# A change to a kernel

A Trainium2 kernel in Tile. Each change is traced through the code before it is run; then its result is given, and at the end why.

## The inputs

From the reference program:

~~~python
D_MODEL = 1024
BATCH = 1
SEQ = 256
DEPTH = 1
HEAD_DIM = 64
CONV_WIDTH = D_MODEL // 4
RET_WIDTH = D_MODEL // 4
ATT_WIDTH = D_MODEL // 2
MIX_WIDTH = CONV_WIDTH + RET_WIDTH + ATT_WIDTH
RET_HEADS = RET_WIDTH // HEAD_DIM
ATT_HEADS = ATT_WIDTH // HEAD_DIM
CONV_K = 31
RET_CHUNK = 128
MOBA_BLOCK = 256
MOBA_TOPK = 3
Q_CHUNK = 32
RMS_EPS = 1e-6
LN_EPS = 1e-5
NEG = -1e30
IN_SIZES = (CONV_WIDTH, CONV_WIDTH, CONV_WIDTH,
            RET_WIDTH, RET_WIDTH, RET_WIDTH, RET_WIDTH,
            ATT_WIDTH, ATT_WIDTH, ATT_WIDTH, ATT_WIDTH)
IN_WIDTH = sum(IN_SIZES)
SPLIT_POINTS = tuple(int(s) for s in np.cumsum(IN_SIZES)[:-1])
kernel_name = "hymba_conv_retention_moba_hybrid"
_drawn_inputs = setup_inputs
def setup_inputs(seed: int = 0) -> dict:
    key = jax.random.key(seed)
    ks = jax.random.split(key, 12)
    f32 = jnp.float32
    x = jax.random.normal(ks[0], (BATCH, SEQ, D_MODEL), f32)
    norm_g = 1.0 + 0.05 * jax.random.normal(ks[1], (DEPTH, D_MODEL), f32)
    w_in = jax.random.normal(ks[2], (DEPTH, D_MODEL, IN_WIDTH), f32) * D_MODEL ** -0.5
    conv_w = jax.random.normal(ks[3], (DEPTH, CONV_K, CONV_WIDTH), f32) * CONV_K ** -0.5
    conv_b = 0.02 * jax.random.normal(ks[4], (DEPTH, CONV_WIDTH), f32)
    conv_ln_g = 1.0 + 0.05 * jax.random.normal(ks[5], (DEPTH, CONV_WIDTH), f32)
    conv_ln_b = 0.02 * jax.random.normal(ks[6], (DEPTH, CONV_WIDTH), f32)
    conv_pw_w = jax.random.normal(ks[7], (DEPTH, CONV_WIDTH, CONV_WIDTH), f32) * CONV_WIDTH ** -0.5
    conv_pw_b = 0.02 * jax.random.normal(ks[8], (DEPTH, CONV_WIDTH), f32)
    w_out = jax.random.normal(ks[9], (DEPTH, MIX_WIDTH, D_MODEL), f32) * MIX_WIDTH ** -0.5
    final_g = 1.0 + 0.05 * jax.random.normal(ks[10], (D_MODEL,), f32)
    return {"x": x, "norm_g": norm_g, "w_in": w_in, "conv_w": conv_w, "conv_b": conv_b,
            "conv_ln_g": conv_ln_g, "conv_ln_b": conv_ln_b, "conv_pw_w": conv_pw_w,
            "conv_pw_b": conv_pw_b, "w_out": w_out, "final_g": final_g}
def setup_inputs(seed=0):
    import zlib
    import numpy as np
    out = dict(_drawn_inputs(seed))
    spreads = {}
    factors = {'conv_b': 8.0, 'conv_ln_g': 5.448, 'conv_ln_b': 8.0, 'conv_pw_b': 8.0}
    for name, (base, spread) in spreads.items():
        noise = np.random.default_rng([zlib.crc32(name.encode()), seed]).standard_normal(out[name].shape)
        drawn = base * np.exp(spread * noise) if base else spread * noise
        out[name] = __import__('jax').numpy.asarray(drawn.astype(out[name].dtype))
    for name, factor in factors.items():
        out[name] = (out[name] * factor).astype(out[name].dtype)
    return out
~~~

## The kernel

This version passes the check below.

~~~python
from contextlib import ExitStack
import numpy as np
import concourse.bass as bass
import concourse.tile as tile
from concourse import mybir
from concourse.masks import make_identity
from concourse._compat import with_exitstack
F32 = mybir.dt.float32
BF16 = mybir.dt.bfloat16
F32R = mybir.dt.float32r
AF = mybir.ActivationFunctionType
ALU = mybir.AluOpType
PSUM = bass.MemoryType.PSUM
P = 128
SEQ = 256
D = 1024
KC = D // P
HD = 64
TAPS = 31
RET_HEADS = 4
ATT_HEADS = 8
GW = 512
WARM = 8
RAW, PARTS = 7, 8
SPLIT_AHEAD, LOAD_AHEAD = 4, 6
ON_DVE = set(range(11))
A_VAL, A_GLU, A_GATE, R_Q, R_K, R_V, R_GATE, M_Q, M_K, M_V, M_GATE = (
    0, 256, 512, 768, 1024, 1280, 1536, 1792, 2304, 2816, 3328)
FIRST = [(A_VAL, P), (A_GLU, P), (A_VAL + P, P), (A_GLU + P, P), (R_V, 256), (R_GATE, 256)]
STEPS = ["rq0", "rk0", "rq1", "rk1", "ag0", "ag1"] + [f"mv{i}" for i in range(4)] + \
    [f"mg{i}" for i in range(4)] + ["mq0", "pw"] + [f"{a}{i}" for i in range(4) for a in ("mq", "mk")][1:]
SLOT = {"rq": R_Q, "rk": R_K, "ag": A_GATE, "mg": M_GATE, "mq": M_Q, "mk": M_K}
ROW = {"mv": M_V}
CH = 32
FILL = {"rq0": 4, "rk0": 5, "rq1": 4, "rk1": 4, "ag0": 4, "ag1": 5, "mv0": 5, "mv1": 5, "mv2": 5, "mv3": 5, "mg0": 5,
        "mg1": 5, "mg2": 6}
@with_exitstack
def hybrid(ctx: ExitStack, tc: tile.TileContext, xt, xn, wi, wo, taps, pw, fg, dec, bias, out):
    nc = tc.nc
    const = ctx.enter_context(tc.tile_pool(name="const", bufs=1))
    rawp = ctx.enter_context(tc.tile_pool(name="rawp", bufs=RAW))
    hlp = ctx.enter_context(tc.tile_pool(name="hlp", bufs=PARTS))
    work = ctx.enter_context(tc.tile_pool(name="work", bufs=2))
    psum = ctx.enter_context(tc.tile_pool(name="psum", bufs=6, space=PSUM))
    accp = ctx.enter_context(tc.tile_pool(name="accp", bufs=2, space=PSUM))
    ctx.enter_context(tc.manual_schedule())
    def bank(name):
        return psum.tile([P, 512], F32, name=name, tag="ps")
    def side(name):
        return accp.tile([P, 512], F32, name=name, tag="acc")
    w_of = lambda n: nc.const_aps.tensor(1.0, [P, n], BF16)
    p_warm = side("p_warm")
    for _ in range(WARM):
        nc.tensor.matmul(p_warm, w_of(P), w_of(512), start=True, stop=True)
    tiny = const.tile([P, 2], F32, name="tiny")
    nc.gpsimd.memset(tiny, 0.0)
    nc.scalar.activation(tiny[:, 1:2], tiny[:, 0:1], AF.Sigmoid)
    mhalf = const.tile([P, 8], F32, name="mhalf")
    nc.gpsimd.memset(mhalf, -0.5)
    ident = const.tile([P, P], F32, name="ident")
    make_identity(nc, ident)
    u = const.tile([P, 2, TAPS - 1 + SEQ], F32, name="u")
    nc.gpsimd.memset(u[:, :, :TAPS - 1], 0.0)
    units = []
    for k in range(KC):
        for i in range(2 if k < 2 else 1):
            n = GW if k < 2 else 2 * GW
            units.append((wi, k * 2 * GW + i * GW, n, f"g{k}_{i}"))
    ROWS = len(units)
    at_step, off = {}, KC * 2 * GW
    for name in STEPS:
        at_step[name] = len(units)
        if name == "pw":
            units.append((pw, 0, 512, name))
        else:
            units.append((wi, off, 2 * GW, name))
            off += 2 * GW
    WO = len(units)
    units += [(wo, h * KC * GW + 2 * i * GW, 2 * GW, f"o{h}_{i}") for i in range(4) for h in range(2)]
    raws, parts = {}, {}
    def load(j):
        src, off, n, name = units[j]
        raws[j] = rawp.tile([P, 1024], F32, name="raw_" + name, tag="raw")[:, :n]
        nc.sync.dma_start(out=raws[j], in_=src[:, off:off + n])
    def high(j):
        n, name = units[j][2:]
        hi = hlp.tile([P, 1024], F32R, name="hi_" + name, tag="hi")[:, :n]
        lo = hlp.tile([P, 1024], F32R, name="lo_" + name, tag="lo")[:, :n]
        nc.scalar.copy(out=hi, in_=raws[j])
        parts[j] = hi, lo
    def low(j):
        hi, lo = parts[j]
        eng = nc.vector if j in ON_DVE else nc.gpsimd
        eng.tensor_tensor(out=lo, in0=raws.pop(j), in1=hi.bitcast(F32), op=ALU.subtract)
    at = {"load": 0, "split": 0}
    def ahead(j):
        while at["load"] < min(len(units), j + LOAD_AHEAD + 1) or at["split"] < min(len(units), j + SPLIT_AHEAD + 1):
            if at["split"] < min(at["load"], j + SPLIT_AHEAD + 1) and at["load"] - at["split"] >= RAW - 1 or \
                    at["load"] >= min(len(units), j + LOAD_AHEAD + 1):
                high(at["split"])
                low(at["split"])
                at["split"] += 1
            else:
                load(at["load"])
                extra.get(at["load"], lambda: None)()
                at["load"] += 1
    xt_sb = const.tile([P, CH + KC * SEQ], F32, name="xt_sb", tag="xt_dec")
    xh = const.tile([P, KC, SEQ], F32R, name="xh")
    xl = const.tile([P, KC, SEQ], F32R, name="xl")
    xn_sb = const.tile([P, 2, D], F32, name="xn_sb")
    ch = const.tile([P, CH], F32, name="ch")
    cb = [ch[:, 8 + c:9 + c] for c in range(2)]
    lng = [ch[:, 10 + c:11 + c] for c in range(2)]
    lnb = [ch[:, 12 + c:13 + c] for c in range(2)]
    pwb = [ch[:, 14 + c:15 + c] for c in range(2)]
    tp = const.tile([P, 2, TAPS], F32, name="tp")
    dec_sb = const.tile([P, RET_HEADS, 384], F32, name="dec_sb", tag="xt_dec")
    bias_sb = {0: const.tile([P, 4, 384], F32, name="bias0")}
    fg_sb = const.tile([P, D], F32, name="fg_sb")
    def load_x(k):
        a, b = (0 if k == 0 else CH + k * SEQ), CH + (k + 1) * SEQ
        nc.sync.dma_start(out=xt_sb[:, a:b], in_=xt[:, a:b])
    def load_fg():
        nc.sync.dma_start(out=fg_sb, in_=bass.AP(tensor=fg.tensor, offset=fg.offset, ap=[[0, P], [1, D]]))
    def load_bias(i):
        if i:
            bias_sb[i] = const.tile([P, 4, 384], F32, name="bias1", tag="xt_dec")
        nc.sync.dma_start(out=bias_sb[i], in_=bias[:, 4 * i:4 * i + 4])
    extra = {ROWS + 1: lambda: nc.sync.dma_start(out=tp, in_=taps),
             ROWS + 3: lambda: nc.sync.dma_start(out=dec_sb, in_=dec),
             ROWS + 9: lambda: load_bias(0),
             ROWS + 13: lambda: load_bias(1),
             WO + 7: load_fg}
    def x_chunk(k):
        src, g = xt_sb[:, CH + k * SEQ:CH + (k + 1) * SEQ], xt_sb[:, k:k + 1]
        if k == 0:
            nc.vector.tensor_scalar(xh[:, k], src, g, None, op0=ALU.mult)
        else:
            nc.scalar.activation(xh[:, k], src, AF.Copy, scale=g)
        nc.vector.scalar_tensor_tensor(xl[:, k], src, g, xh[:, k].bitcast(F32), op0=ALU.mult, op1=ALU.subtract)
    def rsqrt(dst, src, n, mul, add):
        t = work.tile([P, 8], F32, name="rs_t", tag="rs_t")[:, :n]
        nc.vector.tensor_scalar(t, src, mul, add, op0=ALU.mult, op1=ALU.add)
        nc.gpsimd.tensor_tensor(out=dst, in0=t, in1=mhalf[:, :n], op=ALU.pow)
    ss = const.tile([P, 2], F32, name="ss")
    rstd = const.tile([P, 2], F32, name="rstd")
    rb_sb = const.tile([P, SEQ], F32, name="rb_sb")
    def square(b):
        junk = work.tile([P, D], BF16, name="junk", tag="junk", bufs=1)
        nc.scalar.activation(junk, xn_sb[:, b], AF.Square, accum_out=ss[:, b:b + 1])
    def mm3(p, lh, ll, rh, rl, first, last):
        nc.tensor.matmul(p, lh, rh, start=first, stop=False)
        nc.tensor.matmul(p, ll, rh, start=False, stop=False)
        return nc.tensor.matmul(p, lh, rl, start=False, stop=last)
    pa = [bank(f"p_a{i}")[:, :SEQ] for i in range(4)]
    pv = [bank("p_rv0"), side("p_rv1")]
    def first_block(k, pieces):
        for w, part in ((0, 0), (0, 1), (1, 0)):
            for i, hi, lo in pieces:
                wt, xs = lo if w else hi, xl if part else xh
                flags = dict(start=(k == 0 and w == 0 and part == 0), stop=(k == KC - 1 and w == 1))
                if i == 0:
                    for c in range(4):
                        nc.tensor.matmul(pa[c], wt[:, c * P:(c + 1) * P], xs[:, k], **flags)
                else:
                    for b in range(2):
                        nc.tensor.matmul(pv[b], xs[:, k, b * P:(b + 1) * P], wt, **flags)
    j = 0
    load_x(0)
    for k in range(KC):
        mine = [j, j + 1] if k < 2 else [j]
        for m in mine:
            load(m)
        if k < KC - 1:
            load_x(k + 1)
        if k in (3, 5):
            nc.sync.dma_start(out=xn_sb[:, k // 4], in_=xn[:, k // 4])
        high(mine[0])
        x_chunk(k)
        low(mine[0])
        for m in mine[1:]:
            high(m)
            low(m)
        if k in (5, 6):
            square(k - 5)
        if k == 6:
            rsqrt(rstd, ss, 2, 1.0 / D, 1e-6)
        if k < 2:
            for i, m in enumerate(mine):
                first_block(k, [(i, *parts.pop(m))])
        else:
            hi, lo = parts.pop(j)
            first_block(k, [(i, hi[:, i * GW:(i + 1) * GW], lo[:, i * GW:(i + 1) * GW]) for i in range(2)])
        j += len(mine)
    nc.vector.tensor_copy(out=ch, in_=xt_sb[:, :CH])
    at["load"] = at["split"] = ROWS
    ahead(ROWS - 1)
    rb = side("p_rb")
    for b in range(2):
        nc.tensor.matmul(rb[:, b * P:(b + 1) * P], rstd[:, b:b + 1].to_broadcast([P, P]), ident, start=True, stop=True)
    nc.scalar.copy(out=rb_sb, in_=rb[:, :SEQ])
    mv = const.tile([P, 2, 512], F32, name="mv")
    mgate = const.tile([P, 4, SEQ], F32, name="mgate")
    rv = const.tile([P, 2, 256], F32, name="rv")
    rgate = const.tile([P, 2, 256], F32, name="rgate")
    def slot(name, between):
        hi, lo = parts.pop(at_step[name])
        p = bank("p_" + name)[:, :SEQ]
        for k in range(KC):
            s = slice(k * P, (k + 1) * P)
            nc.tensor.matmul(p, hi[:, s], xh[:, k], start=(k == 0), stop=False)
            nc.tensor.matmul(p, hi[:, s], xl[:, k], start=False, stop=False)
        for f in between:
            f()
        for k in range(KC):
            s = slice(k * P, (k + 1) * P)
            nc.tensor.matmul(p, lo[:, s], xh[:, k], start=False, stop=(k == KC - 1))
        return p
    row_banks = {}
    def row(name, between):
        hi, lo = parts.pop(at_step[name])
        g, i = name[:2], int(name[2])
        if i == 0:
            row_banks[g] = [bank(f"p_{g}{b}") for b in range(2)]
        for w in range(2):
            if w:
                for f in between:
                    f()
            for k in (2 * i, 2 * i + 1):
                s = slice((k % 2) * GW, (k % 2 + 1) * GW)
                for part in range(2 - w):
                    for b in range(2):
                        nc.tensor.matmul(row_banks[g][b], (xl if part else xh)[:, k, b * P:(b + 1) * P],
                                         (lo if w else hi)[:, s], start=(k == 0 and w == 0 and part == 0),
                                         stop=(k == KC - 1 and w == 1))
        return row_banks[g]
    def scaled(dst, p):
        nc.vector.tensor_tensor(out=dst, in0=p, in1=rb_sb, op=ALU.mult)
    yh = const.tile([P, KC, SEQ], F32R, name="yh")
    yl = const.tile([P, KC, SEQ], F32R, name="yl")
    def put_y(c, src):
        nc.scalar.copy(out=yh[:, c], in_=src)
        nc.vector.tensor_tensor(out=yl[:, c], in0=src, in1=yh[:, c].bitcast(F32), op=ALU.subtract)
    agate = const.tile([P, 2, SEQ], F32, name="agate")
    sh = const.tile([P, 2, SEQ], F32R, name="sh")
    sll = const.tile([P, 2, SEQ], F32R, name="sll")
    acc = [const.tile([P, SEQ], F32, name=f"acc{c}") for c in range(2)]
    sums = [side(f"sums{c}")[:, :SEQ] for c in range(2)]
    todo = [(c, t) for t in range(TAPS) for c in range(2)]
    def glu(c, val, gl):
        sg = work.tile([P, SEQ], F32, name="sg", tag="sg", bufs=1)
        scaled(sg, gl)
        nc.scalar.activation(sg, sg, AF.Sigmoid)
        scaled(val, val)
        nc.vector.tensor_tensor(out=u[:, c, TAPS - 1:], in0=val, in1=sg, op=ALU.mult)
    def fill(n):
        for c, t in todo[:n]:
            w = tp[:, c, t:t + 1]
            if t == 0:
                nc.vector.tensor_scalar(sums[c], u[:, c, :SEQ], w, cb[c], op0=ALU.mult, op1=ALU.add)
            else:
                to = acc if t == TAPS - 1 else sums
                nc.vector.scalar_tensor_tensor(to[c], u[:, c, t:t + SEQ], w, sums[c],
                                               op0=ALU.mult, op1=ALU.add)
        del todo[:n]
    yn = const.tile([P, 2, 256], F32, name="yn")
    def conv_norm():
        for b in range(2):
            p = bank(f"p_ln{b}")
            for c in range(2):
                nc.tensor.transpose(p[:, c * P:(c + 1) * P], acc[c][:, b * P:(b + 1) * P], ident)
            s6 = work.tile([P, 6], F32, name="ln_s", tag="ln_s")
            mvv = work.tile([P, 2], F32, name="ln_mv", tag="ln_mv")
            rs = work.tile([P, 1], F32, name="ln_r", tag="ln_r")
            nc.vector.bn_stats(out=s6, in_=p[:, :256])
            nc.vector.bn_aggr(out=mvv, in_=s6)
            rsqrt(rs, mvv[:, 1:2], 1, 1.0, 1e-5)
            norms.append((b, p, mvv, rs))
    norms = []
    def conv_scale():
        for b, p, mvv, rs in norms:
            nc.vector.tensor_scalar(yn[:, b], p[:, :256], mvv[:, 0:1], rs, op0=ALU.subtract, op1=ALU.mult)
    def conv_back():
        for c in range(2):
            p = bank(f"p_z{c}")[:, :SEQ]
            for b in range(2):
                nc.tensor.transpose(p[:, b * P:(b + 1) * P], yn[:, b, c * P:(c + 1) * P], ident)
            nc.scalar.activation(sh[:, c], p, AF.Silu, bias=lnb[c], scale=lng[c])
            nc.scalar.activation(p, p, AF.Silu, bias=lnb[c], scale=lng[c])
            nc.vector.tensor_tensor(out=sll[:, c], in0=p, in1=sh[:, c].bitcast(F32), op=ALU.subtract)
    def conv_point():
        pwh, pwl = parts.pop(at_step["pw"])
        for c in range(2):
            p = bank(f"p_pw{c}")[:, :SEQ]
            for k in range(2):
                s = slice(k * 256 + c * P, k * 256 + (c + 1) * P)
                mm3(p, pwh[:, s], pwl[:, s], sh[:, k], sll[:, k], k == 0, k == 1)
            nc.vector.scalar_tensor_tensor(p, p, pwb[c], agate[:, c], op0=ALU.add, op1=ALU.mult)
            put_y(c, p)
    rq, rk, st = {}, {}, {}
    def heads(p, name):
        t = work.tile([P, SEQ], F32, name=name, tag=name)
        scaled(t, p)
        return t
    def ret_scores(c):
        ps = [bank(f"p_st{2 * c + a}") for a in range(2)]
        for lhs, rhs, o, n in ((slice(0, P), slice(0, SEQ), 0, 256), (slice(P, SEQ), slice(P, SEQ), 256, P)):
            for a in range(2):
                r = slice(HD * a, HD * (a + 1))
                nc.tensor.matmul(ps[a][:, o:o + n], rk[c][r, lhs], rq[c][r, rhs], start=True, stop=True)
        for a in range(2):
            h = 2 * c + a
            st[h] = work.tile([P, 384], F32, name=f"st{h}", tag="st", bufs=4)
            nc.vector.tensor_tensor(out=st[h], in0=ps[a][:, :384], in1=dec_sb[:, h], op=ALU.mult)
    yr = const.tile([P, 2, 256], F32, name="yr")
    rets = []
    def ret_values():
        for b in range(2):
            p = bank(f"p_ro{b}")
            for h in range(RET_HEADS):
                hs = slice(h * HD, (h + 1) * HD)
                nc.tensor.matmul(p[:, hs], st[h][:, b * P:(b + 1) * P], rv[:, 0, hs], start=True, stop=(b == 0))
                if b:
                    nc.tensor.matmul(p[:, hs], st[h][:, SEQ:], rv[:, 1, hs], start=False, stop=True)
            mv_ = work.tile([P, RET_HEADS, 2], F32, name="gn_mv", tag="gn_mv")
            s6 = {}
            for h in range(RET_HEADS):
                hs = slice(h * HD, (h + 1) * HD)
                s6[h] = work.tile([P, 6], F32, name="gn_s", tag="gn_s", bufs=4)
                nc.vector.bn_stats(out=s6[h], in_=p[:, hs])
            for h in range(RET_HEADS):
                nc.vector.bn_aggr(out=mv_[:, h], in_=s6[h])
            rs = work.tile([P, RET_HEADS], F32, name="gn_r", tag="gn_r")
            rsqrt(rs, mv_[:, :, 1], RET_HEADS, 1.0, 1e-5)
            g3 = rgate[:, b].rearrange("p (h d) -> p h d", d=HD)
            nc.gpsimd.tensor_tensor(out=g3, in0=g3, in1=rs[:, :, None].to_broadcast([P, RET_HEADS, HD]), op=ALU.mult)
            p3 = p[:, :256].rearrange("p (h d) -> p h d", d=HD)
            nc.vector.tensor_tensor(out=p3, in0=p3, in1=mv_[:, :, 0:1].to_broadcast([P, RET_HEADS, HD]),
                                    op=ALU.subtract)
            rets.append(p)
    def ret_back():
        for b, p in enumerate(rets):
            nc.vector.tensor_tensor(out=yr[:, b], in0=p[:, :256], in1=rgate[:, b], op=ALU.mult)
        for c in range(2):
            p = bank(f"p_yr{c}")[:, :SEQ]
            for b in range(2):
                nc.tensor.transpose(p[:, b * P:(b + 1) * P], yr[:, b, c * P:(c + 1) * P], ident)
            put_y(2 + c, p)
    mq, mk, pt, pr = {}, {}, {}, {}
    def scores(hp):
        ps = [bank(f"p_sc{hp}{a}") for a in range(2)]
        for lhs, n, o in ((slice(P, 256), 256, 0), (slice(0, P), P, 256)):
            for a in range(2):
                r = slice(HD * a, HD * (a + 1))
                nc.tensor.matmul(ps[a][:, o:o + n], mq[hp][r, lhs], mk[hp][r, :n], start=True, stop=True)
        soft = []
        for a in range(2):
            h = 2 * hp + a
            pr[h] = work.tile([P, 384], F32, name="pr", tag="st", bufs=4)
            mn = work.tile([P, 2], F32, name="mn", tag="mn", bufs=4)
            sm = work.tile([P, 2], F32, name="sm", tag="sm", bufs=4)
            halves = ((1, slice(0, 256)), (0, slice(256, 384)))
            for b, s in halves:
                nc.vector.tensor_tensor_reduce(ps[a][:, s], ps[a][:, s], bias_sb[h // 4][:, h % 4, s], -0.125, 3.0e38,
                                               ALU.add, ALU.min, mn[:, b:b + 1])
                nc.scalar.activation(ps[a][:, s], ps[a][:, s], AF.Exp, bias=mn[:, b:b + 1], scale=-1.0,
                                     accum_out=sm[:, b:b + 1])
            soft.append((pr[h], ps[a], sm, halves))
        for p, e, sm, halves in soft:
            ri = work.tile([P, 2], F32, name="ri", tag="ri", bufs=4)
            nc.vector.reciprocal(ri, sm)
            for b, s in halves:
                nc.vector.tensor_scalar(p[:, s], e[:, s], ri[:, b:b + 1], None, op0=ALU.mult)
    def turn(hp):
        for a in range(2):
            h = 2 * hp + a
            p = bank(f"p_pt{h}")
            for o, s in ((0, 256), (P, 0), (256, P)):
                nc.tensor.transpose(p[:, o:o + P], pr[h][:, s:s + P], ident)
            pt[h] = work.tile([P, 384], F32, name="pt", tag="pt", bufs=3)
            (nc.scalar.copy if a else nc.vector.tensor_copy)(out=pt[h], in_=p[:, :384])
    def values(hp):
        p = bank(f"p_o{hp}")[:, :SEQ]
        for part in range(2):
            for a in range(2):
                h = 2 * hp + a
                hs, r = slice(h * HD, (h + 1) * HD), slice(HD * a, HD * (a + 1))
                if part == 0:
                    nc.tensor.matmul(p[r], mv[:, 0, hs], pt[h][:, :256], start=True, stop=False)
                else:
                    nc.tensor.matmul(p[r, P:], mv[:, 1, hs], pt[h][:, 256:], start=False, stop=True)
        nc.vector.tensor_tensor(out=p, in0=p, in1=mgate[:, hp], op=ALU.mult)
        put_y(4 + hp, p)
    first, mid, then = {}, {}, {}
    def plan(table, name, f, *args):
        table.setdefault(name, []).append(lambda: f(*args))
    def after(name, n):
        order = [s for s in STEPS if s != "pw"] + [f"o{k}" for k in range(4)]
        return order[order.index(name) + n]
    for c in range(2):
        plan(mid, after(f"rk{c}", 1), ret_scores, c)
    plan(mid, "mv0", ret_values)
    plan(then, "mv2", ret_back)
    plan(then, "mg3", conv_norm)
    plan(then, "mq0", conv_scale)
    plan(mid, "mk0", conv_back)
    plan(mid, "mk0", lambda: nc.scalar.activation(tiny[:, 1:2], tiny[:, 0:1], AF.Exp))
    plan(mid, "mk1", conv_point)
    for hp in range(4):
        k = f"mk{hp}"
        plan(mid, after(k, 1), scores, hp)
        plan(mid, after(k, 3), turn, hp)
        plan(mid, after(k, 4), values, hp)
    glu(0, pa[0], pa[1])
    glu(1, pa[2], pa[3])
    for b in range(2):
        nc.scalar.activation(rgate[:, b], pv[b][:, 256:], AF.Silu, scale=rstd[:, b:b + 1])
        nc.scalar.activation(rv[:, b], pv[b][:, :256], AF.Copy, scale=rstd[:, b:b + 1])
    for name in STEPS:
        g, i = name[:2], name[-1]
        ahead(at_step[name])
        for f in first.get(name, ()):
            f()
        between = mid.get(name, ())
        if g == "pw":
            for f in between:
                f()
        elif g in ROW:
            ps = row(name, between)
            if i == "3":
                for b in range(2):
                    nc.scalar.activation(mv[:, b], ps[b], AF.Copy, scale=rstd[:, b:b + 1])
        else:
            p = slot(name, between)
            if g in ("ag", "mg"):
                t = (agate if g == "ag" else mgate)[:, int(i)]
                scaled(t, p)
                nc.scalar.activation(t, t, AF.Silu)
            else:
                {"rq": rq, "rk": rk, "mq": mq, "mk": mk}[g][int(i)] = heads(p, g)
        for f in then.get(name, ()):
            f()
        fill(FILL.get(name, 0))
    ss2 = const.tile([P, 2, 3], F32, name="ss2")
    ps = {}
    def out_part(half, b, c0, k):
        p = ps[half, b, c0]
        n = p.shape[1]
        hi, lo = parts[WO + 2 * (k // 2) + half]
        c0 += (k % 2) * GW
        s = slice(b * P, (b + 1) * P)
        mm3(p, yh[:, k, s], yl[:, k, s], hi[:, c0:c0 + n], lo[:, c0:c0 + n], k == 0, k == KC - 1)
    keys = [(half, b, c0, n) for b in range(2) for half in range(2)
            for c0, n in (((0, 256), (256, 256)) if half and b else ((0, 512),))]
    for half, b, c0, n in keys:
        ps[half, b, c0] = (side if half and b else bank)(f"p_out{half}{b}{c0}")[:, :n]
    for k in range(4):
        ahead(WO + 2 * k)
        for half, b, c0, _ in keys[:2]:
            out_part(half, b, c0, k)
        for f in mid.get(f"o{k}", ()):
            f()
        for half, b, c0, _ in keys[2:]:
            out_part(half, b, c0, k)
        for f in then.get(f"o{k}", ()):
            f()
    for b in range(2):
        rs = slice(b * P, (b + 1) * P)
        pieces = [key for key in ps if key[1] == b]
        t = work.tile([P, 2], F32, name="fin_t", tag="fin_t")
        r = work.tile([P, 1], F32, name="fin_r", tag="fin_r")
        yg = work.tile([P, 768], F32, name="yg", tag="yg", bufs=1)
        early = 768 if b else GW
        if b == 0:
            for k in range(4, 7):
                for half, _, c0 in pieces:
                    out_part(half, b, c0, k)
        for i, (half, _, c0) in enumerate(pieces):
            for k in range(4 if b else 7, 8):
                out_part(half, b, c0, k)
            p = ps[half, b, c0]
            n = p.shape[1]
            cs = slice(half * GW + c0, half * GW + c0 + n)
            y = xn_sb[:, b, cs]
            now, old = t[:, i % 2:i % 2 + 1], t[:, 1 - i % 2:2 - i % 2]
            nc.vector.tensor_tensor(out=y, in0=p, in1=y, op=ALU.add)
            if cs.stop <= early:
                nc.gpsimd.tensor_tensor(out=yg[:, cs], in0=y, in1=fg_sb[:, cs], op=ALU.mult)
            if i != 2:
                junk = work.tile([P, D], BF16, name="junk", tag="junk", bufs=1)
                nc.scalar.activation(junk[:, :n], y, AF.Square, accum_out=ss2[:, b, i:i + 1])
            if i == 0:
                nc.vector.tensor_scalar(now, ss2[:, b, 0:1], 1.0 / D, 1e-6, op0=ALU.mult, op1=ALU.add)
            elif i == 1:
                nc.vector.scalar_tensor_tensor(now, ss2[:, b, i:i + 1], 1.0 / D, old, op0=ALU.mult, op1=ALU.add)
            else:
                sq = work.tile([P, 256], F32, name="sq", tag="sq", bufs=1)
                nc.vector.tensor_tensor_reduce(sq, y, y, 1.0 / D, old, ALU.mult, ALU.add, now)
        nc.gpsimd.tensor_tensor(out=r, in0=now, in1=mhalf[:, :1], op=ALU.pow)
        o = xn_sb[:, b]
        nc.vector.scalar_tensor_tensor(o[:, early:], o[:, early:], r, fg_sb[:, early:], op0=ALU.mult, op1=ALU.mult)
        nc.sync.dma_start(out=out[rs, early:], in_=o[:, early:])
        cs = slice(0, 256 if b else GW)
        nc.scalar.activation(o[:, cs], yg[:, cs], AF.Copy, scale=r)
        nc.scalar.dma_start(out=out[rs, cs], in_=o[:, cs])
        if b:
            nc.vector.tensor_scalar(o[:, 256:early], yg[:, 256:early], r, None, op0=ALU.mult)
            nc.sync.dma_start(out=out[rs, 256:early], in_=o[:, 256:early])
def _constants():
    h = np.arange(RET_HEADS, dtype=np.float64)
    log_g = np.log1p(-np.exp2(-5.0 - h))
    j = np.arange(P)[:, None]
    i = np.arange(SEQ)[None, :]
    diff = np.concatenate([i - j, (i - j)[:, :P]], axis=1).astype(np.float64)
    dec = np.where(diff >= 0, np.exp(log_g[:, None, None] * np.maximum(diff, 0.0)), 0.0) * HD ** -0.5
    p = np.arange(P)[:, None]
    d = np.concatenate([P + p - np.arange(SEQ)[None, :], p - np.arange(P)[None, :]], axis=1).astype(np.float64)
    slopes = 8.0 * 2.0 ** (-8.0 * (np.arange(ATT_HEADS) + 1.0) / ATT_HEADS)
    bias = -slopes[:, None] * np.where(d >= 0, d, 1e35)[:, None, :]
    return (np.ascontiguousarray(dec.transpose(1, 0, 2).astype(np.float32)), bias.astype(np.float32))
def kernel(x, norm_g, w_in, conv_w, conv_b, conv_ln_g, conv_ln_b, conv_pw_w, conv_pw_b, w_out, final_g):
    import concourse.bacc as _bacc
    from concourse.bass_utils import run_bass_kernel_spmd as _run
    f = lambda a: np.ascontiguousarray(np.asarray(a))
    x2 = f(x)[0]
    w3 = f(w_in)[0].reshape(KC, P, -1).transpose(1, 0, 2)
    groups = [FIRST]
    for name in STEPS:
        if name[:2] in SLOT:
            groups.append([(SLOT[name[:2]] + int(name[2]) * P, P)])
        elif name[-1] == "0" and name[:2] in ROW:
            groups.append([(ROW[name[:2]], GW)])
    wi = np.concatenate(
        [np.concatenate([w3[:, :, a:a + n] for a, n in g], axis=2).reshape(P, -1) for g in groups], axis=1)
    wo3 = f(w_out)[0].reshape(KC, P, D).transpose(1, 0, 2)
    wo = np.concatenate([wo3[:, :, h * GW:(h + 1) * GW].reshape(P, -1) for h in range(2)], axis=1)
    by_part = lambda a: f(a)[0].reshape(-1, P).T
    chan = np.concatenate([by_part(norm_g), by_part(conv_b), by_part(conv_ln_g), by_part(conv_ln_b),
                           by_part(conv_pw_b), np.zeros((P, 16), np.float32)], axis=1)
    dec, bias = _constants()
    arrays = {
        "xt": np.concatenate([chan, x2.reshape(SEQ, KC, P).transpose(2, 1, 0).reshape(P, -1)], axis=1),
        "xn": x2.reshape(2, P, D).transpose(1, 0, 2),
        "wi": wi,
        "wo": wo,
        "taps": f(conv_w)[0].reshape(TAPS, 2, P).transpose(2, 1, 0),
        "pw": f(conv_pw_w)[0].reshape(2, P, 256).transpose(1, 0, 2).reshape(P, -1),
        "fg": f(final_g),
        "dec": dec,
        "bias": bias,
    }
    arrays = {"in_" + k: np.ascontiguousarray(v) for k, v in arrays.items()}
    nc = _bacc.Bacc("TRN2", target_bir_lowering=False, num_devices=1)
    args = [nc.dram_tensor(k, v.shape, mybir.dt.from_np(v.dtype), kind="ExternalInput").ap()
            for k, v in arrays.items()]
    args.append(nc.dram_tensor("out_0", (SEQ, D), F32, kind="ExternalOutput").ap())
    with tile.TileContext(nc, schedule_with_timeline_sim=True) as tc:
        hybrid(tc, *args)
    r = _run(nc, [arrays], core_ids=[0])
    return r.results[0]["out_0"].reshape(1, SEQ, D)
~~~

## The check

Each version is built for the chip and then run in the instruction-level simulator with its race detector on. The run must end, and the outputs must be finite and agree with the reference within bounds. A version can fail by a data race, a semaphore race, a deadlock, NaN or inf, wrong values, a read of memory that it has not written, or a refusal by the build. The simulator fills memory that was never written with NaN and refuses most reads of bytes that still belong to an earlier tile. Tile gives a tile its slot at its first write; tiles of one tag take their slots in the order in which the code first writes them, while other ready work may be reordered; a deadlock over slots is found when the kernel is built.

## Change 1, to the kernel above

~~~diff
--- before.py
+++ after.py
@@ -20,10 +20,10 @@
 RET_HEADS = 4
 ATT_HEADS = 8
 GW = 512
-WARM = 8
+WARM = 7
 RAW, PARTS = 7, 8
 SPLIT_AHEAD, LOAD_AHEAD = 4, 6
-ON_DVE = set(range(11))
+ON_DVE = set(range(10))
 A_VAL, A_GLU, A_GATE, R_Q, R_K, R_V, R_GATE, M_Q, M_K, M_V, M_GATE = (
     0, 256, 512, 768, 1024, 1280, 1536, 1792, 2304, 2816, 3328)
 FIRST = [(A_VAL, P), (A_GLU, P), (A_VAL + P, P), (A_GLU + P, P), (R_V, 256), (R_GATE, 256)]
@@ -62,10 +62,10 @@
     u = const.tile([P, 2, TAPS - 1 + SEQ], F32, name="u")
     nc.gpsimd.memset(u[:, :, :TAPS - 1], 0.0)
     units = []
+    CUTS = [(0, 256, 1024)] + [(0, 1024)] * (KC - 1)
     for k in range(KC):
-        for i in range(2 if k < 2 else 1):
-            n = GW if k < 2 else 2 * GW
-            units.append((wi, k * 2 * GW + i * GW, n, f"g{k}_{i}"))
+        for a, b in zip(CUTS[k], CUTS[k][1:]):
+            units.append((wi, k * 2 * GW + a, b - a, f"g{k}_{a}"))
     ROWS = len(units)
     at_step, off = {}, KC * 2 * GW
     for name in STEPS:
@@ -117,8 +117,8 @@
     dec_sb = const.tile([P, RET_HEADS, 384], F32, name="dec_sb", tag="xt_dec")
     bias_sb = {0: const.tile([P, 4, 384], F32, name="bias0")}
     fg_sb = const.tile([P, D], F32, name="fg_sb")
-    def load_x(k):
-        a, b = (0 if k == 0 else CH + k * SEQ), CH + (k + 1) * SEQ
+    def load_x(k0, k1):
+        a, b = (0 if k0 == 0 else CH + k0 * SEQ), CH + k1 * SEQ
         nc.sync.dma_start(out=xt_sb[:, a:b], in_=xt[:, a:b])
     def load_fg():
         nc.sync.dma_start(out=fg_sb, in_=bass.AP(tensor=fg.tensor, offset=fg.offset, ap=[[0, P], [1, D]]))
@@ -156,41 +156,40 @@
     pv = [bank("p_rv0"), side("p_rv1")]
     def first_block(k, pieces):
         for w, part in ((0, 0), (0, 1), (1, 0)):
-            for i, hi, lo in pieces:
+            for a, hi, lo in pieces:
                 wt, xs = lo if w else hi, xl if part else xh
                 flags = dict(start=(k == 0 and w == 0 and part == 0), stop=(k == KC - 1 and w == 1))
-                if i == 0:
-                    for c in range(4):
-                        nc.tensor.matmul(pa[c], wt[:, c * P:(c + 1) * P], xs[:, k], **flags)
-                else:
+                n = wt.shape[1]
+                for c in range(a // P, min(4, (a + n) // P)):
+                    nc.tensor.matmul(pa[c], wt[:, c * P - a:(c + 1) * P - a], xs[:, k], **flags)
+                if a + n > GW:
                     for b in range(2):
-                        nc.tensor.matmul(pv[b], xs[:, k, b * P:(b + 1) * P], wt, **flags)
+                        nc.tensor.matmul(pv[b], xs[:, k, b * P:(b + 1) * P], wt[:, n - GW:], **flags)
     j = 0
-    load_x(0)
+    load_x(0, 1)
     for k in range(KC):
-        mine = [j, j + 1] if k < 2 else [j]
+        mine = list(range(j, j + len(CUTS[k]) - 1))
         for m in mine:
             load(m)
-        if k < KC - 1:
-            load_x(k + 1)
-        if k in (3, 5):
-            nc.sync.dma_start(out=xn_sb[:, k // 4], in_=xn[:, k // 4])
+        if k in (0, 2, 4):
+            load_x(k + 1, KC if k == 4 else k + 3)
+        if k in (4, 6):
+            nc.sync.dma_start(out=xn_sb[:, k // 6], in_=xn[:, k // 6])
+        if k:
+            x_chunk(k)
         high(mine[0])
-        x_chunk(k)
+        if k == 0:
+            x_chunk(k)
         low(mine[0])
         for m in mine[1:]:
             high(m)
             low(m)
-        if k in (5, 6):
-            square(k - 5)
-        if k == 6:
+        if k in (6, 7):
+            square(k - 6)
+        if k == 7:
             rsqrt(rstd, ss, 2, 1.0 / D, 1e-6)
-        if k < 2:
-            for i, m in enumerate(mine):
-                first_block(k, [(i, *parts.pop(m))])
-        else:
-            hi, lo = parts.pop(j)
-            first_block(k, [(i, hi[:, i * GW:(i + 1) * GW], lo[:, i * GW:(i + 1) * GW]) for i in range(2)])
+        for m, a in zip(mine, CUTS[k]):
+            first_block(k, [(a, *parts.pop(m))])
         j += len(mine)
     nc.vector.tensor_copy(out=ch, in_=xt_sb[:, :CH])
     at["load"] = at["split"] = ROWS
~~~

### Trace

1. The hunks, in order.
 - `WARM = 7`: one fewer warm-up matmul into `p_warm` (tag "acc").
 - `ON_DVE = set(range(10))`: changes which units' `low` runs on VectorE.
 - `CUTS`: unit widths and offsets of the first group, hence `ROWS`, `at_step`, `WO`.
 - `load_x(k0, k1)`: chunk ranges of `xt_sb`.
 - `first_block`: slices of hi/lo, and banks `pa[0..3]`, `pv[0..1]`.
 - The `k` loop: order of DMAs into `xt_sb` and `xn_sb`, order of `x_chunk` against `high`, and the steps at which `square` and `rsqrt` run.

2. `WARM`. `p_warm` is written with `start=True, stop=True` and never read. Seven writes still make it the first tile of tag "acc". The order in that tag stays `p_warm`, `p_rv1`, `p_rb`, `sums0`, `sums1` and then the two output tiles made by `side`, so the slot sequence is unaltered.

3. Unit counts. Before: 2+2+6 = 10 units, so `ROWS` = 10 and rq0 was unit 10, the last in `range(11)`. After: `CUTS[0]` has three marks, giving 2 units, and seven others give 1 each, so `ROWS` = 9. Unit 9 is rq0, the last in `range(10)`. The engine split is the same relative to `ROWS`. `extra` keys are `ROWS + ...` and `WO + 7`, so they move along, and `off` for STEPS still starts at `KC * 2 * GW`.

4. Offsets in DRAM. `wi` holds the FIRST group as [P, 8, 1024] flattened, so row block k starts at k*1024. Units: k=0: (0, 256) and (256, 768); k=1: (1024, 1024); k=7: (7168, 1024), ending at 8192. Every column is covered once. The widest unit is 1024, the width of the raw, hi and lo tiles. For the 768 unit, only `[:, :768]` is loaded, copied, subtracted and read.

5. `first_block` by hand.
 - k=0, a=0, n=256: `range(0, min(4, 2))` gives c=0,1 with slices 0:128 and 128:256; 256 > 512 is false, so no `pv`.
 - k=0, a=256, n=768: `range(2, min(4, 8))` gives c=2,3, slices 0:128 and 128:256 of the piece, which are columns 256..512. Then `wt[:, 256:]` is 512 wide, columns 512..1024.
 - k=1 and k=7, a=0, n=1024: c=0..3, and `wt[:, 512:]`.
 
 Each `pv` matmul is 512 fp32, one bank. All 128-wide stationary slices stay inside their pieces.

6. Could a start flag clear another group's sum? The PSUM page of the Trainium skill says the clearing covers the whole bank over the written quadrants. Each `pa[c]` is its own tile in a full bank (`bank(...)` allocates 512 fp32), and `pv[0]`, `pv[1]` are too. `start` holds only at k=0, w=0, part=0, and each bank is addressed by exactly one piece at k=0, so it gets one start. `stop` falls at k=7, w=1. Each bank receives hi·xh, hi·xl, lo·xh for all eight k: the same sum as before. First writes in tag "ps" remain pa0, pa1, pa2, pa3, p_rv0.

7. Is every chunk of `xt_sb` written before `x_chunk(k)` reads it? `load_x(0, 1)` writes 0..288, including the 32 channel columns. At k=0, `load_x(1, 3)` writes 288..800, chunks 1 and 2. At k=2, `load_x(3, 5)` writes 800..1312. At k=4, `load_x(5, KC)` writes 1312..2080, which is CH + 8*256, the tile's end. k=1 reads 288..544 after the DMA traced at k=0; k=3 and k=4 read after that of k=2; k=5,6,7 after that of k=4. At k=6 nothing further is loaded. The scale `xt_sb[:, k:k+1]` comes from the first DMA. These are traced read-after-write pairs, for which Tile makes the waits.

8. `x_chunk` order. At k=0: `high(0)` on ScalarE, `xh[:,0]` and `xl[:,0]` on VectorE, then `low(0)`. At k≥1: ScalarE writes `xh[:,k]`, VectorE writes `xl[:,k]` from it, then `high` and `low`. `low` still follows `high`, whose `parts[j]` it takes. `first_block` follows all of them, so its operands have writers earlier in the trace.

9. `xn_sb` and the statistics. k=4 gives `4 // 6` = 0, k=6 gives 1, so both halves are loaded. `square(0)` runs at k=6 and `square(1)` at k=7, each after its DMA. `rsqrt(rstd, ss, ...)` runs at k=7 after both columns of `ss` are written. `rstd` is first read by the `rb` matmuls after the loop. `junk` has one buffer; the second square waits for the first on the same engine.

10. Can a slot wait close a cycle? The sync queue issues x0, u0, u1, x1-2, u2, u3, x3-4, u4, u5, x5-7, xn0, u6, u7, xn1, u8. With `RAW` = 7, u7 needs u0's slot, freed by `high(0)` and `low(0)`. Those need only x0 and u0, earlier in the queue. u8 needs u1, likewise split at k=0. With `PARTS` = 8, hi/lo of u8 needs u0's parts released by the k=0 matmuls, which depend on u0 and chunk 0. ScalarE at k=6 runs `x_chunk(6)`, `high(7)`, `square(0)`; all their DMAs stand ahead of u8. Every wait points backwards.

11. After the loop. j = 9 = `ROWS`, and `parts` is empty. `ahead(ROWS - 1)` loads up to `ROWS+5`, then splits `ROWS..ROWS+3`, as before relative to `ROWS`. `dec_sb` shares tag "xt_dec" with `xt_sb`; its DMA at `ROWS+3` is traced after the copy into `ch`, the last read of `xt_sb`. The eight `wo` parts still come last in their ring, eight units for eight slots, and the preceding units are consumed in an unchanged order.

12. Operand legality. `wt.shape[1]` is taken from sliced access patterns, as `p.shape[1]` is elsewhere. hi, lo, xh and xl are still written as F32R by the same instructions. No tile grows and no engine newly touches PSUM.

13. Forecast. No fault was found. The riskiest access is the 768-wide piece at k=0, where a wrong slice would shift columns; `wt[:, c * P - a:(c + 1) * P - a]` and `wt[:, n - GW:]` give the right columns. The merged x loads come next, closed by `load_x(k + 1, KC if k == 4 else k + 3)`. The version should pass, with accumulation order per bank kept.

Verdict before the run: it passes the check (chance of passing: 95 in 100).

### Result

The version passed the check. It also gave the right result on a Trainium2 chip.

## Why change 1 passed

A near version read memory that it had not written, or went out of bounds:

~~~text
RuntimeError: Attempt to read data for sbuf tensor xt_sb_95 (id: 10) accessed memory that's uninitialized
~~~

From that version to this one:

~~~diff
--- before.py
+++ after.py
@@ -173,5 +173,5 @@
             load(m)
         if k in (0, 2, 4):
-            load_x(k + 1, min(k + 3, KC))
+            load_x(k + 1, KC if k == 4 else k + 3)
         if k in (4, 6):
             nc.sync.dma_start(out=xn_sb[:, k // 6], in_=xn[:, k // 6])
~~~

The change replaces one x load per chunk by three merged loads at `if k in (0, 2, 4):`, on top of `load_x(0, 1)`. Easiest to break is coverage of `xt_sb`: each chunk needs a DMA traced before its `x_chunk(k)`. `load_x(k0, k1)` writes up to column `CH + k1 * SEQ`. The four loads write 0..288, 288..800, 800..1312 and, at k=4, 1312..2080, the tile's end. The last holds only because of `KC if k == 4 else k + 3`: it puts three chunks, 5 to 7, into one load, since no load follows at k=6.

The near version had `min(k + 3, KC)`. At k=4 that is 7, so the load stopped at 32 + 7*256 = 1824, and chunk 7 (columns 1824..2080) had no writer at all. Its message, "Attempt to read data for sbuf tensor xt_sb_95 ... uninitialized", fits that gap. The reader is likely the ScalarE copy in `x_chunk(7)`, `nc.scalar.activation(xh[:, k], src, AF.Copy, scale=g)`; the message names the tensor, not the instruction. The deciding rule, that a read like this one of unwritten memory is refused, comes from the check's text and the message. Tile orders a read behind its writer, but it cannot supply a missing one.

The trace in hindsight. The forecast was right. Step 7 decided it: its column ranges recount to 288, 800, 1312 and 2080, and "At k=6 nothing further is loaded" is exactly the fact that makes the wider load at k=4 necessary. Step 13 quoted the same line but ranked the 768-wide weight piece above it; the near run shows that the merged loads were a real place to fail. The result also settles the doubts of steps 5, 6 and 10 for this version: slices, start flags and slot waits gave right values and no deadlock, in the simulator and on the chip.

To carry over. When per-step loads are merged into fewer, wider ones, write out the range of each load and check that together they reach the tile's end, the last one above all, and that each is traced before the first read of its range.
